# A change to a kernel

A Trainium2 kernel in raw Bass. Each change is traced through the code before it is run; then its result is given, and at the end why.

## The inputs

From the reference program:

~~~python
D_MODEL = 1024
BATCH = 1
SEQ = 512
DEPTH = 1
HEAD_DIM = D_MODEL // 16
RET_HEADS = 8
NSA_HEADS = 8
NSA_KV_GROUPS = 2
HEADS_PER_GROUP = NSA_HEADS // NSA_KV_GROUPS
RET_WIDTH = RET_HEADS * HEAD_DIM
NSA_WIDTH = NSA_HEADS * HEAD_DIM
MIX_WIDTH = RET_WIDTH + NSA_WIDTH
KV_WIDTH = NSA_KV_GROUPS * HEAD_DIM
RET_CHUNK = 128
RET_ROPE_BASE = 10000.0
NSA_ROPE_BASE = 500000.0
ROPE_DIM = HEAD_DIM // 4
CMP_BLOCK = 32
CMP_STRIDE = 16
CMP_HIDDEN = 256
SLC_BLOCK = 64
SLC_TOPK = 16
WINDOW = 512
NSA_QBLK = 64
NEG = -1e30
BIG = 1e9
EPS = 1e-6
SPLITS = (RET_WIDTH, RET_WIDTH, RET_WIDTH, RET_WIDTH, NSA_WIDTH, 6 * KV_WIDTH, 3 * NSA_HEADS, NSA_WIDTH)
PROJ_WIDTH = sum(SPLITS)
CHUNK = 64
HEAD_DIM_2 = 64
H_SB = 8
H_CH = 8
W_SB = H_SB * HEAD_DIM_2
W_CH = H_CH * HEAD_DIM_2
MIX_WIDTH_2 = W_SB + W_CH
LOOKBACK = 8
BAND = (LOOKBACK + 1) * CHUNK
REL_CLIP = 128
Q_BLOCK = 128
D_FF = 2816
PLE_DIM = 256
NEG_INF = -1e30
_drawn_inputs = setup_inputs
def setup_inputs(seed=0):
    out = dict(first_inputs(seed))
    for name, value in second_inputs(seed + 1).items():
        if name != "x":
            out[name + "_2"] = value
    return out
def setup_inputs(seed=0):
    import zlib
    import numpy as np
    out = dict(_drawn_inputs(seed))
    spreads = {}
    factors = {'g_post': 2.729,
     'cmp_pe_k': 8.0,
     'cmp_w1_k': 2.773,
     'cmp_w2_k': 2.838,
     'cmp_pe_v': 4.865,
     'rel_bias_2': 8.0,
     'g_ffn2_pre_2': 2.855,
     'g_ffn2_post_2': 4.161}
    for name, (base, spread) in spreads.items():
        noise = np.random.default_rng([zlib.crc32(name.encode()), seed]).standard_normal(out[name].shape)
        drawn = base * np.exp(spread * noise) if base else spread * noise
        out[name] = __import__('jax').numpy.asarray(drawn.astype(out[name].dtype))
    for name, factor in factors.items():
        out[name] = (out[name] * factor).astype(out[name].dtype)
    return out
~~~

## The kernel

This version passes the check below. Parts that the changes do not touch are left out, as marked.

~~~python
from contextlib import ExitStack
import numpy as np
import concourse.bass as bass
from concourse import mybir
P = 128
SEQ = 512
DM = 1024
KT = DM // P
TT = SEQ // P
HD = 64
NH = 8
FF = 2816
FT = FF // P
# ... lines 14 to 25 left out
F32R = mybir.dt.float32r
BF16 = mybir.dt.bfloat16
I32 = mybir.dt.int32
# ... lines 29 to 36 stand in the diff
SLOTS = 4
ROT, TOK, GATE, CMP = "rot", "tok", "gate", "cmp"
P1_KIND = [ROT] * 8 + [TOK] * 4 + [GATE] * 4 + [ROT] * 4 + [CMP] * 2 + [ROT] * 2 + [TOK] * 4 + [GATE] * 4
def build(nc, a):
    with ExitStack() as ctx:
# ... lines 42 to 45 left out
        OFF_U = OFF_X + 16 * KB
        OFF_RAW = OFF_U + 32 * KB
        OFF_WH = OFF_RAW + 16 * KB
# ... lines 49 to 51 left out
        def at(name, off, shape, dt=F32):
            return nc.alloc_sbuf_tensor_at(name, shape, dt, offset=off)
# ... lines 54 to 58 left out
        Y_U = at("Y_U", OFF_U, [P, KT, SEQ])
        RAW = at("RAW", OFF_RAW, [P, SLOTS, 1024])
        WH = at("WH", OFF_WH, [P, SLOTS, 1024], F32R)
        WL = at("WL", OFF_RAW, [P, SLOTS, 1024], F32R)
        def hb(name, kb, shape, dt=F32):
            return at(name, OFF_H + kb * KB, shape, dt)
        HH = hb("HH", 0, [P, FT, SEQ], F32R)
        HL = hb("HL", 44, [P, FT, SEQ], F32R)
# ... lines 67 to 84 left out
        KCF = hb("KCF", 59, [P, 4, 32])
        KPH, KPL = hb("KPH", 48, [P, 4, P], F32R), hb("KPL", 50, [P, 4, P], F32R)
        SCT = at("SCT", OFF_U + 4 * KB, [P, 2, SEQ])
        HIDT = hb("HIDT", 62, [P, 2, 2, 62])
        SCB = at("SCB", OFF_U, [P, TT, NH, 32])
        QAH, QAL = hb("QAH", 0, [P, 4, SEQ], F32R), hb("QAL", 8, [P, 4, SEQ], F32R)
        KAH, KAL = hb("KAH", 16, [P, 4, SEQ], F32R), hb("KAL", 24, [P, 4, SEQ], F32R)
        VAH, VAL = hb("VAH", 32, [P, 4, SEQ], F32R), hb("VAL", 40, [P, 4, SEQ], F32R)
        QBH, QBL = hb("QBH", 48, [P, 4, SEQ], F32R), hb("QBL", 56, [P, 4, SEQ], F32R)
        KBH, KBL = hb("KBH", 64, [P, 4, SEQ], F32R), hb("KBL", 72, [P, 4, SEQ], F32R)
        VBH, VBL = hb("VBH", 80, [P, 4, SEQ], F32R), hb("VBL", 88, [P, 4, SEQ], F32R)
        YA, YB = hb("YA", 0, [P, 4, SEQ]), hb("YB", 8, [P, 4, SEQ])
        SQA = hb("SQA", 16, [P, 4, SEQ])
        MBH, MBL = hb("MBH", 16, [P, 4, SEQ], F32R), hb("MBL", 24, [P, 4, SEQ], F32R)
# ... lines 99 to 103 left out
        KEPT_AT = {"p2": (16, 24, 32, 40, 64, 72, 80, 88), "p6": ("w0", "w1", 0, 8, 32, 40, 64, 72),
                   "pg": (16, 24, 48, 56, 64, 72, 80, 88)}
        KEPT = {kb: (hb(f"KEPT_H{kb}", kb, [P, 1024], F32R), hb(f"KEPT_L{kb}", kb + 4, [P, 1024], F32R))
# ... lines 107 to 112 stand in the diff
        FC = [at(f"FC{n}", OFF_T + (4 + 2 * n) * 2 * KB, [P, 16, 2, NC]) for n in range(2)]
        AH = at("AH", OFF_WH, [P, 4, SEQ], F32R)
        AL = at("AL", OFF_WH + 8 * KB, [P, 4, SEQ], F32R)
# ... lines 116 to 122 left out
        def small(name, shape, dt=F32):
            n = int(np.prod(shape[1:])) * (2 if dt == BF16 else 4)
            t = at(name, top[0], shape, dt)
# ... lines 126 to 134 left out
        VECS = small("VECS", [P, 72])
# ... lines 136 to 149 left out
        V_F1PRE, V_F1POST, V_MPRE, V_MPOST = 40, 48, 56, 64
        VEC2 = small("VEC2", [P, 32])
        V2_F2PRE, V2_F2POST, V2_PLE, V2_SB, V2_BAND = 0, 8, 16, 24, 28
        B = [nc.alloc_psum_tensor(f"B{n}", [P, SEQ], F32) for n in range(8)]
        def sem(name):
            return ctx.enter_context(nc.semaphore(name))
        raw_here = [sem(f"raw_here{n}") for n in range(SLOTS)]
# ... lines 157 to 159 left out
        x_again, w1_here, decay_here, w2_here = sem("x_again"), sem("w1_here"), sem("decay_here"), sem("w2_here")
        bias_here, ple_here, out_done = sem("bias_here"), sem("ple_here"), sem("out_done")
        w_hi, w_lo, mm = sem("w_hi"), sem("w_lo"), sem("mm")
# ... lines 163 to 172 left out
            def mark(self, ins):
                self.n += 1
                ins.then_inc(self.sem, 1)
                return ins
        def wait(eng, s, value):
            if value > 0:
                eng.wait_ge(*((s.sem, s.base + value) if isinstance(s, Event) else (s, value)))
        uses, last = {}, {}
        def use(phase, index, bank, event, value):
            uses[phase, index] = (bank, last.get(bank))
            last[bank] = (event, value)
        def plan_banks():
            n, gates = 0, 0
            for d in range(32):
                if P1_KIND[d] == ROT:
                    use("p1", d, n % 3, E["q_copy"], P1_ROT[d] + 1)
                elif P1_KIND[d] == GATE:
                    gates += 1
                    use("p1", d, n % 3, E["gates"], gates)
                elif P1_KIND[d] == CMP:
                    use("p1", d, n % 3, E["k_flat"], 8 * (d - 20 + 1))
                n += P1_KIND[d] != TOK
            for first, up, down, t, n0 in (("p2", "f1", "d1", 0, 0), ("p6", "f2", "d2", 4, FT)):
                if first == "p6":
                    for n in range(16):
                        use("p5", n, n % 4, E["p5_q"], n + 1)
                for n in range(16):
                    use(first, n, n % 4, E["y_copy"], 8 * t + n + 1)
# ... lines 201 to 208 stand in the diff
                use("pg", n, n % 4, E["pl_s"], n + 1)
        def mm3(out, lh, ll, rh, rl, start, stop, **kw):
            nc.tensor.matmul(out, lh, rh, start=start, stop=False, **kw)
            nc.tensor.matmul(out, lh, rl, start=False, stop=False, **kw)
            return nc.tensor.matmul(out, ll, rh, start=False, stop=stop, **kw)
        E = {n: Event(n) for n in (
            "silu_c converted ada_dot shift x_n gain_cols x_sq angle sines x_stats x_rms x_rstd u_t u_hi u_lo "
            "y_copy y_sq y_sum y_st y_rms y_rstd y_t x_new nu_hi nu_lo n_sq n_sum n_st n_rms n_rstd half "
# ... lines 217 to 222 left out
            "pt_hi pt_lo ep pl_s".split())}
        pl_y, at_x, at_m, at_hi, at_lo = (Event(n) for n in "pl_y at_x at_m at_hi at_lo".split())
        f_g, f_s, f_u, f_h, f_hh, f_hl = (sem(n) for n in "f_g f_s f_u f_h f_hh f_hl".split())
        NSA = {n: Event("nsa_" + n) for n in "s max exp rec sc tr hi lo pv".split()}
        BAND = {n: Event("", NSA[n], 16 if n == "pv" else 64) for n in "s max exp rec sc tr hi lo pv".split()}
        SBN = {n: Event("sbn_" + n) for n in "y sq st std rec m hi lo".split()}
        BDN = {n: Event("", SBN[n], {"y": 8, "std": 1, "rec": 1}.get(n, 4)) for n in "y sq st std rec m hi lo".split()}
# ... lines 230 to 233 left out
        P1_ROT = {d: r for r, d in enumerate(d for d in range(32) if P1_KIND[d] == ROT)}
        ROT_HI = ([(QRH[:, j, :], 1.0) for j in range(4)] + [(KRH[:, j, :], 1.0) for j in range(4)]
# ... lines 236 to 240 left out
        P5_LO = [W[:, j, :] for W in (QAL, KAL, QBL, KBL) for j in range(4)]
        P5_SCALE = ([SCALE] * 4 + [1.0] * 4) * 2
# ... lines 243 to 251 stand in the diff
            return 1536 if kj == 0 else (h % 2) * 768 + {3: 0, 2: P, 1: 3 * P}[kj]
        def pair_rows(h):
            return slice(64 * (h % 2), 64 * (h % 2) + 64)
        def nsa_unit(h, kind, i):
            g, j, L = h // 4, h % 4, (i + 1) * P
            rows, cols = slice(64 * g, 64 * g + 64), slice(i * P, (i + 1) * P)
            o = slice(kind * P + g * HD, kind * P + (g + 1) * HD)
# ... lines 259 to 262 left out
        def band_unit(h, i):
            L = (i + 1) * P
            rows, cols = slice(64 * (h % 2), 64 * (h % 2) + 64), slice(i * P, (i + 1) * P)
            o = slice(h * HD, (h + 1) * HD)
# ... lines 267 to 271 left out
        BAND_UNITS = [band_unit(h, i) for h in range(NH) for i in range(TT)]
        block = ctx.enter_context(nc.Block())
# ... lines 274 to 281 stand in the diff
                             rows.rearrange("(m p) k -> p m k", p=P)).then_inc(ada_here[n], 16)
            sp.dma_start(CROW[:, :], a["c"].partition_broadcast(P)).then_inc(c_here, 16)
            sp.dma_start(VECS[:, :], a["vecs"]).then_inc(vecs_here, 16)
            for k in range(2):
                sp.dma_start(X[:, 4 * k:4 * k + 4, :],
# ... lines 287 to 294 left out
            for c in range(2, SLOTS):
# ... lines 296 to 298 left out
            for d in range(SLOTS, N_DENSE):
                if d - SLOTS in PHASE_OF:
                    sp.wait_ge(w_lo, d - SLOTS + 1)
                else:
                    sp.wait_ge(mm, d - SLOTS + 1)
                load(d, d % SLOTS)
            for t in (8, 9):
                for k in range(KT):
                    wait(sp, E["x_new"], 8 * t + k + 1)
                    sp.dma_start(a["out"][k * P:(k + 1) * P, cols_of(t)], X[:, k, cols_of(t)]).then_inc(out_done, 16)
            sp.wait_ge(out_done, 16 * 2 * KT)
        @block.gpsimd
        def _(pool):
# ... lines 312 to 330 left out
            pool.wait_ge(mm, D_P2)
# ... lines 332 to 339 left out
            for k in range(2):
                fetch(X[:, 4 * k:4 * k + 4, :], a["x"][4 * k * P:(4 * k + 4) * P].rearrange("(k p) n -> p k n", p=P), x_again)
            def sum_y(t, k):
                h = cols_of(t)
# ... lines 344 to 348 left out
            def sum_n(t, k):
                h, c = cols_of(t), t
# ... lines 351 to 355 left out
            def sums(t, order):
                for who, k in order:
                    if who == "y":
                        sum_y(t + 1, k)
                    else:
# ... lines 361 to 367 stand in the diff
            for k in range(1, 7):
# ... lines 369 to 375 stand in the diff
            fetch(BIAS[:, :, :], a["bias"], bias_here)
            def drop_later(tile, done):
# ... lines 378 to 389 left out
            sums(4, SHORT)
            for k in range(1, 7):
                sum_n(5, k)
            pool.wait_ge(mm, D_D2)
            wait(pool, f_hl, 44)
# ... lines 395 to 399 left out
        def _(act):
            chain = Chain(act, "act_chain")
            def f(out, in_, func, **kw):
                return nc.scalar.activation(out, in_, func, **kw)
            def table_set(which):
                nc.scalar.add_instruction(mybir.InstLoadActFuncSet(
                    name=nc.get_next_instruction_name(), engine=mybir.EngineType.Activation, ins=[], outs=[],
                    act_func_set_id=which))
# ... lines 408 to 414 stand in the diff
                if m >= 2:
                    wait(act, E["y_sum"], 6 * t + max(1, m - 2))
                E["y_sq"].mark(f(T[8 + m % 2][:, cols_of(t)], src, ACT.Square))
            def y_out(t, m, bank, Y):
                y_square(t, m, bank[:, cols_of(t)])
                E["y_copy"].mark(f(Y[:, m, cols_of(t)], bank[:, cols_of(t)], ACT.Copy))
            def y_rms(t):
                wait(act, E["y_st"], 2 * t + 2)
                E["y_rms"].mark(f(T[7][:, cols_of(t)], B[4][:, cols_of(t)], ACT.Sqrt, scale=1.0 / DM, bias=EPS))
            def n_rms(t):
                wait(act, E["n_st"], 2 * t + 2)
                E["n_rms"].mark(f(T[6][:, cols_of(t)], B[5][:, cols_of(t)], ACT.Sqrt, scale=1.0 / DM, bias=EPS))
            def next_hi(t, k, scale):
                h = cols_of(t)
                wait(act, E["x_new"], 8 * t + k + 1)
                if scale is None:
                    E["nu_hi"].mark(f(UH[:, k, h], X[:, k, h], ACT.Copy))
                    return
                E["nu_hi"].mark(f(UH[:, k, h], X[:, k, h], ACT.Copy, scale=scale[:, k:k + 1]))
                c = t
                if k >= 2:
                    wait(act, E["n_sum"], 6 * c + max(1, k - 2))
                E["n_sq"].mark(f(T[2 + k % 2][:, h], X[:, k, h], ACT.Square))
# ... lines 438 to 440 left out
            def rms(bank, tile):
                wait(act, E["x_stats"], KT)
                E["x_rms"].mark(f(tile[:, :], bank[:, :], ACT.Sqrt, scale=1.0 / DM, bias=EPS))
# ... lines 444 to 471 left out
            for d in range(32):
                if d + 2 < 32:
                    hi_of_weights(d + 2)
                act.wait_ge(mm, d + 1)
                kind = P1_KIND[d]
                bank = B[uses["p1", d][0]] if kind != TOK else None
# ... lines 478 to 488 left out
                if d and P1_KIND[d - 1] == ROT:
                    r = P1_ROT[d - 1]
                    wait(act, E["q_rot"], r + 1)
                    dst, scale = ROT_HI[r]
# ... lines 493 to 526 left out
            def softmax_units(units, tag, finish):
                N = len(units)
                for n in range(N + 9):
# ... lines 530 to 535 left out
                    if 3 <= n < N + 3:
# ... lines 537 to 541 left out
                        tag["hi"].mark(f(dst, PT_BANK[u % 2][:, 0:(i + 1) * P].rearrange("p (b q) -> p b q", q=P), ACT.Copy))
                    finish(n)
            def nsa_finish(n):
                if n == 65:
                    hi_of_weights(32)
                    hi_of_weights(33)
                if n >= 13 and (n - 13) % 8 == 0:
# ... lines 549 to 551 left out
                    at_x.mark(f(T[10 + (h // 2) % 2][pair_rows(h), :], B[h % 2][0:HD, :], ACT.Copy))
                if n >= 23 and (n - 23) % 16 == 0:
                    p = (n - 23) // 16
                    wait(act, at_m, p + 1)
                    at_hi.mark(f(UH[:, 4 + p, :], T[10 + p % 2][:, :], ACT.Copy))
            softmax_units(NSA_UNITS, NSA, nsa_finish)
            def project_out(phase, d0, t, scale, up):
                table_set(SQRT_SET)
# ... lines 560 to 566 stand in the diff
                    act.wait_ge(mm, d0 + m + 1)
                    if m == 0:
                        hi_of_weights(up)
                        hi_of_weights(up + 1)
                    elif m < 3:
                        hi_of_weights(up + m + 1)
# ... lines 573 to 583 stand in the diff
                    if j >= 2:
                        hi_of_weights(d0 + j + 2)
                    if j % 2 == 0:
                        act.wait_ge(f_g, n0 + j // 2 + 1)
                        f(T[2 + j // 2][:, :], T[j // 2][:, :], ACT.Silu).then_inc(f_s, 1)
                    else:
                        act.wait_ge(f_h, n0 + j // 2 + 1)
                        f(HH[:, j // 2, :], T[5][:, :], ACT.Copy).then_inc(f_hh, 1)
                c4 = d0 // 4
                with act.Fori(1, 11) as i:
                    for j in range(4):
                        nxt = (j + 2) % 4
                        act.wait_ge(raw_here[nxt], i * 16 + 16 * (c4 + 1 + (j >= 2)))
                        f(WH[:, nxt, :], RAW[:, nxt, :], ACT.Copy).then_inc(w_hi, 1)
                        if j % 2 == 0:
                            act.wait_ge(f_g, i * 2 + (n0 + j // 2 + 1))
                            f(T[2 + j // 2][:, :], T[j // 2][:, :], ACT.Silu).then_inc(f_s, 1)
# ... lines 601 to 631 stand in the diff
                d = D_P5 + c
                if 2 <= c < 22:
                    hi_of_weights(d + 2)
                if P5_KIND[c] == TOK:
                    if c % 4 == 3:
                        act.wait_ge(mm, d + 1)
                        wait(act, E["rt"], 1)
                        VH = VAH if c < 12 else VBH
                        for t in range(TT):
                            E["p5_vhi"].mark(f(VH[:, t, :], B[4 + t][:, :], ACT.Copy, scale=RT[:, t:t + 1]))
                else:
                    wait(act, E["p5_q"], n + 1)
                    E["p5_hi"].mark(f(P5_HI[n], T[n % 2][:, :], ACT.Copy))
                    n += 1
            def head_out(tag, h, Y, done, count):
                p = h // 2
                wait(act, done, count)
                tag["y"].mark(f(Y[pair_rows(h), p, :], B[h % 2][0:HD, :], ACT.Copy))
                if h % 2 == 1:
                    wait(act, tag["y"], h + 1)
                    tag["sq"].mark(f(SQA[:, p, :], Y[:, p, :], ACT.Square))
            def heads_rms(tag, bank, tile):
# ... lines 654 to 657 left out
                tag["hi"].mark(f(MH[:, p, :], tiles[p % 2][:, :], ACT.Copy))
            table_set(EXP_LN_SET)
            for n in range(32 + 6):
# ... lines 661 to 678 left out
                if 1 <= n <= 32:
# ... lines 680 to 684 left out
                    E["sb_sph"].mark(f(SPH[:, o:o + L], SP_RING[u % 4][:, 0:L], ACT.Copy))
# ... lines 686 to 691 left out
            def band_finish(n):
                if n == 32:
                    table_set(SQRT_SET)
                if n == 33:
                    wait(act, BAND["pv"], 7)
                    hi_of_weights(D_P6)
                    hi_of_weights(D_P6 + 1)
# ... lines 699 to 703 left out
            head_out(BDN, 7, YB, BAND["pv"], 8)
            heads_rms(BDN, B[3], T[10])
            for p in range(4):
# ... lines 707 to 725 stand in the diff
                    wait(act, pl_y, n)
                    y_square(8 + u // 8, u % 8, YE[:, u % 8, cols_of(8 + u // 8)])
                if n < 16:
                    m, t = n % 8, 8 + n // 8
# ... lines 730 to 736 stand in the diff
                    E["pl_s"].mark(f(T[m % 2][:, cols_of(t)], B[uses["pg", n][0]][:, cols_of(t)], ACT.Sigmoid))
                if n == 9:
                    y_rms(8)
            y_rms(9)
        @block.vector
        def _(dve):
            chain = Chain(dve, "dve_chain")
            v = nc.vector
            tt, ts, stt = v.tensor_tensor, v.tensor_scalar, v.scalar_tensor_tensor
            def lo_of_weights(d):
# ... lines 747 to 753 stand in the diff
                wait(dve, E["x_rms"], 1)
                E["x_rstd"].mark(v.reciprocal(tile[:, :], tile[:, :]))
                wait(dve, E["x_rstd"], 1)
            def y_rstd(t):
                wait(dve, E["y_rms"], t + 1)
                E["y_rstd"].mark(v.reciprocal(T[7][:, cols_of(t)], T[7][:, cols_of(t)]))
                wait(dve, E["y_rstd"], t + 1)
            def n_rstd(t):
                c = t
                wait(dve, E["n_rms"], c + 1)
                E["n_rstd"].mark(v.reciprocal(T[6][:, cols_of(t)], T[6][:, cols_of(t)]))
            def next_u(t, n, Y, gain, scale, last_stage=False):
                h = cols_of(t)
                if n < KT:
                    wait(dve, E["x_new"], 8 * t + n - 3)
                    E["y_t"].mark(tt(T_RING[n % 4][:, h], Y[:, n, h], T[7][:, h], ALU.mult))
                if 1 <= n <= KT:
                    k = n - 1
                    wait(dve, E["y_t"], 8 * t + k + 1)
                    E["x_new"].mark(stt(X[:, k, h], T_RING[k % 4][:, h], gain[:, k:k + 1], X[:, k, h], ALU.mult, ALU.add))
                if n >= 2 and not last_stage:
                    k = n - 2
                    wait(dve, E["nu_hi"], 8 * t + k + 1)
                    if scale is None:
                        E["nu_lo"].mark(tt(UL[:, k, h], X[:, k, h], UH[:, k, h], ALU.subtract))
                    else:
                        E["nu_lo"].mark(stt(UL[:, k, h], X[:, k, h], scale[:, k:k + 1], UH[:, k, h], ALU.mult, ALU.subtract))
# ... lines 781 to 823 left out
            for d in range(32):
# ... lines 825 to 833 left out
                if kind == CMP:
                    dve.wait_ge(mm, d + 1)
                    kv = d - 20
                    bank = B[uses["p1", d][0]]
# ... lines 838 to 934 left out
            def softmax_units(units, tag, finish):
                N = len(units)
                for n in range(N + 9):
# ... lines 938 to 941 left out
                    if 4 <= n < N + 4:
# ... lines 943 to 945 left out
                        wait(dve, tag["hi"], u + 1)
                        tag["lo"].mark(tt((AL, AL2)[e % 2][:, 0:i + 1, cols],
                                          PT_BANK[u % 2][:, 0:(i + 1) * P].rearrange("p (b q) -> p b q", q=P),
                                          (AH, AH2)[e % 2][:, 0:i + 1, cols], ALU.subtract))
# ... lines 950 to 954 left out
            def nsa_finish(n):
                if n == 66:
                    lo_of_weights(32)
                    lo_of_weights(33)
# ... lines 959 to 962 left out
                if n >= 23 and (n - 23) % 16 == 0:
                    p = (n - 23) // 16
                    wait(dve, at_hi, p + 1)
                    at_lo.mark(tt(UL[:, 4 + p, :], T[10 + p % 2][:, :], UH[:, 4 + p, :], ALU.subtract))
            softmax_units(NSA_UNITS, NSA, nsa_finish)
# ... lines 968 to 982 stand in the diff
                for j in range(4):
                    if j >= 2:
                        lo_of_weights(d0 + j + 2)
                    at_n = n0 + j // 2 + 1
                    dve.wait_ge(mm, d0 + j + 1)
                    if j % 2 == 0:
                        tt(T[j // 2][:, :], B[j][:, :], T[6][:, :], ALU.mult).then_inc(f_g, 1)
                    else:
# ... lines 991 to 995 left out
                        tt(HL[:, j // 2, :], T[5][:, :], HH[:, j // 2, :], ALU.subtract).then_inc(f_hl, 1)
                        dve.wait_ge(f_hl, at_n)
                with dve.Fori(1, 11) as i:
                    for j in range(4):
                        nxt = (j + 2) % 4
                        dve.wait_ge(w_hi, i * 4 + (d0 + j + 3))
                        tt(WL[:, nxt, :], RAW[:, nxt, :], WH[:, nxt, :], ALU.subtract).then_inc(w_lo, 1)
                        at_n = n0 + j // 2 + 1
                        dve.wait_ge(mm, i * 4 + (d0 + j + 1))
                        if j % 2 == 0:
                            tt(T[j // 2][:, :], B[j][:, :], T[6][:, :], ALU.mult).then_inc(f_g, 1)
                        else:
# ... lines 1008 to 1010 left out
                            tt(T[5][:, :], T[4][:, :], T[2 + j // 2][:, :], ALU.mult).then_inc(f_h, 1)
                            dve.wait_ge(f_hh, i * 2 + at_n)
# ... lines 1013 to 1041 stand in the diff
            for c in range(24):
                d = D_P5 + c
                if 2 <= c < 22:
                    lo_of_weights(d + 2)
# ... lines 1046 to 1049 left out
                if P5_KIND[c] == TOK:
                    if c % 4 == 3:
                        VH, VL = (VAH, VAL) if c < 12 else (VBH, VBL)
                        for t in range(TT):
                            wait(dve, E["p5_vhi"], (0 if c < 12 else 4) + t + 1)
                            E["p5_vlo"].mark(stt(VL[:, t, :], B[4 + t][:, :], RT[:, t:t + 1], VH[:, t, :],
                                                 ALU.mult, ALU.subtract))
                else:
                    dve.wait_ge(mm, d + 1)
                    wait(dve, E["p5_lo"], n - 1)
                    q = stt(T[n % 2][:, :], B[uses["p5", n][0]][:, :], P5_SCALE[n], T[6][:, :], ALU.mult, ALU.mult)
                    E["p5_q"].mark(q)
                    wait(dve, E["p5_hi"], n + 1)
                    E["p5_lo"].mark(tt(P5_LO[n], T[n % 2][:, :], P5_HI[n], ALU.subtract))
# ... lines 1064 to 1091 left out
            def heads_scaled(tag, p, Y, gain, tile, tiles):
                wait(dve, tag["lo"], p - 1)
                tag["m"].mark(stt(tiles[p % 2][:, :], Y[:, p, :], VEC2[:, gain + p:gain + p + 1], tile[:, :], ALU.mult, ALU.mult))
            def heads_lo(tag, p, tiles, MH, ML):
                wait(dve, tag["hi"], p + 1)
                tag["lo"].mark(tt(ML[:, p, :], tiles[p % 2][:, :], MH[:, p, :], ALU.subtract))
            def band_finish(n):
                if n == 34:
                    lo_of_weights(D_P6)
                    lo_of_weights(D_P6 + 1)
# ... lines 1102 to 1114 left out
                    heads_lo(BDN, p - 1, T[4:6], MBH, MBL)
            project_out(D_P6, 4, VECS[:, V_MPOST:V_MPOST + 8], VEC2[:, V2_F2PRE:V2_F2PRE + 8], D_F2)
# ... lines 1117 to 1129 stand in the diff
                if n < 3:
                    lo_of_weights(D_PG + 5 + n)
                wait(dve, E["pl_s"], n + 1)
                pl_y.mark(tt(YE[:, m, h], EP[:, m, h], T[m % 2][:, h], ALU.mult))
                if n == 9:
                    y_rstd(8)
                if 10 <= n < 16:
                    next_u(8, n - 10, YE, PLE_GAIN, None, last_stage=True)
            for n in range(6, KT + 1):
                next_u(8, n, YE, PLE_GAIN, None, last_stage=True)
            y_rstd(9)
            for n in range(KT + 1):
                next_u(9, n, YE, PLE_GAIN, None, last_stage=True)
        @block.tensor
        def _(pe):
            mat = nc.tensor.matmul
            def stats(k, bank):
                wait(pe, E["x_sq"], k + 1)
                E["x_stats"].mark(mat(bank[:, :], ONES, SQ[:, k % 2, :], start=(k == 0), stop=(k == KT - 1)))
            def y_stats(t):
                h = cols_of(t)
                wait(pe, E["y_sum"], 6 * t + 6)
                E["y_st"].mark(mat(B[4][:, h], ONES, T[7][:, h], start=True, stop=False))
                wait(pe, E["y_sq"], 8 * t + KT)
                E["y_st"].mark(mat(B[4][:, h], ONES, T[9][:, h], start=False, stop=True))
            def n_stats(t):
                h, c = cols_of(t), t
                wait(pe, E["n_sum"], 6 * c + 6)
                E["n_st"].mark(mat(B[5][:, h], ONES, T[4][:, h], start=True, stop=False))
                wait(pe, E["n_sq"], 8 * c + KT)
                E["n_st"].mark(mat(B[5][:, h], ONES, T[3][:, h], start=False, stop=True))
            def keep_clock(n, operand, bank):
                for _ in range(n):
                    mat(bank[:, :], operand[:, 0:P], operand, start=True, stop=True)
            def first_input(k, after=False):
                if not after:
                    if k == 4:
                        keep_clock(16, WH[:, 0, 0:SEQ], B[7])
                    wait(pe, E["u_lo"], k + 1)
            def wtile(W, d, n, width=P):
                return W[:, d % SLOTS, n * width:(n + 1) * width]
            def bank_of(phase, n):
                bank, freed = uses[phase, n]
                if freed is not None:
                    wait(pe, *freed)
                return B[bank]
            def feature_chunk(d, out, uh, ul, each=None):
                pe.wait_ge(w_lo, d + 1)
# ... lines 1178 to 1183 left out
                ins.then_inc(mm, 1)
                if each is not None:
                    each(KT, True)
            def half_chunk(d, out, uh, ul, t, done, ready=None, between=None):
                h = cols_of(t)
                hi, lo = kept_weights(*PHASE_OF[d]) if d in PHASE_OF else (WH[:, d % SLOTS, :], WL[:, d % SLOTS, :])
                pe.wait_ge(w_lo, d + 1)
                for k in range(KT):
# ... lines 1192 to 1195 left out
                    ks = slice(k * P, (k + 1) * P)
                    ins = mm3(out[:, h], hi[:, ks], lo[:, ks], uh(k)[:, h], ul(k)[:, h], k == 0, k == KT - 1)
                if done is mm:
                    ins.then_inc(mm, 1)
# ... lines 1200 to 1203 left out
            def token_chunk(d, q, N):
                pe.wait_ge(w_lo, d + 1)
# ... lines 1206 to 1211 left out
                ins.then_inc(mm, 1)
# ... lines 1213 to 1314 left out
            def softmax_units(units, tag, before_pv, finish):
                N = len(units)
                for n in range(N + 9):
# ... lines 1318 to 1326 left out
                    if 3 <= n < N + 3:
                        u = n - 3
                        wait(pe, tag["sc"], u + 1)
                        wait(pe, tag["lo"], u - 1)
# ... lines 1331 to 1334 left out
                    if n >= 8 and n % 4 == 0 and (n - 8) // 4 < N // 4:
# ... lines 1336 to 1339 left out
                        wait(pe, tag["lo"], 4 * e + 4)
                        for b in range(TT):
                            ins = mm3(B[h % 2][0:HD, b * P:], *x["v"](b), (AH, AH2)[e % 2][:, b, b * P:],
                                      (AL, AL2)[e % 2][:, b, b * P:], b == 0 and not started, b == TT - 1,
                                      skip_group_check=True)
                        tag["pv"].mark(ins)
                    finish(n)
            def nsa_before(e, h):
                if e % 2 == 0:
                    wait(pe, at_x, h - 1)
                    mat(B[h % 2][0:HD, :], BD[:, h // 4, h % 4, :], PTC[:, h // 4, :], start=True, stop=False,
                        skip_group_check=True)
# ... lines 1352 to 1356 left out
            def project_out(phase, d0, t, uh, ul, first=None):
                for m in range(8):
                    half_chunk(d0 + m, bank_of(phase, m), uh, ul, t, E["half"], ready=first if m == 0 else None)
                for m in range(8):
                    half_chunk(d0 + m, bank_of(phase, 8 + m), uh, ul, t + 1, mm,
                               between=(lambda: y_stats(t)) if m == 0 else None)
            def mlp_up(phase, d0, n0, t):
                for j in range(4):
# ... lines 1365 to 1367 left out
                    half_chunk(d0 + j, bank_of(phase, j), *u_in, t, None, between=between,
                               ready=u_ready(t) if j == 0 else None)
                n_stats(t)
                for j in range(4):
                    half_chunk(d0 + j, B[j], *u_in, t + 1, mm, ready=u_ready(t + 1) if j == 0 else None)
                    if j == 1:
                        n_stats(t + 1)
                with pe.Fori(1, 11) as i:
                    for j in range(4):
                        pe.wait_ge(w_lo, i * 4 + (d0 + j + 1))
                        pe.wait_ge((f_g, f_u)[j % 2], i * 2 + (n0 + j // 2 - 1))
                        for k in range(KT):
# ... lines 1380 to 1401 stand in the diff
                        lambda k: MRL[:, k, :] if k < 4 else UL[:, k, :])
            mlp_up("f1", D_F1, 0, 0)
            mlp_down("d1", D_D1, 2, 0)
# ... lines 1405 to 1410 stand in the diff
                    n_stats(3)
            n = 4
            for c in range(4, 24):
                d = D_P5 + c
# ... lines 1415 to 1420 left out
                else:
                    out = bank_of("p5", n)
                    feature_chunk(d, out, *u_in)
                    n += 1
                if c == 5:
                    wait(pe, E["n_rstd"], 4)
# ... lines 1427 to 1429 left out
            def heads_stats(tag, p, bank):
                wait(pe, tag["sq"], p + 1)
                tag["st"].mark(mat(bank[:, :], ONES, SQA[:, p, :], start=(p == 0), stop=(p == 3)))
            for n in range(32 + 7):
# ... lines 1434 to 1457 left out
                if n >= 7:
# ... lines 1459 to 1463 left out
                    E["sb_pv"].mark(mm3(B[h % 2][0:HD, kj * P:], VAH[:, kj, o], VAL[:, kj, o],
                                        AH[:, u % 4, 0:SEQ - P * kj], AL[:, u % 4, 0:SEQ - P * kj], kj == 3, kj == 0,
                                        skip_group_check=True))
# ... lines 1467 to 1480 left out
            wait(pe, SBN["lo"], 4)
            wait(pe, BDN["std"], 1)
            wait(pe, BDN["y"], 8)
            project_out("p6", D_P6, 4, lambda k: (MAH if k < 4 else MBH)[:, k % 4, :], lambda k: (MAL if k < 4 else MBL)[:, k % 4, :],
                        first=lambda k: None if k < 4 else wait(pe, BDN["lo"], k - 3))
# ... lines 1486 to 1488 left out
            for c in range(2):
                d = D_PP + c
                pe.wait_ge(w_lo, d + 1)
# ... lines 1492 to 1498 left out
                ins.then_inc(mm, 1)
# ... lines 1500 to 1542 left out
def layout(inp):
# ... lines 1544 to 1555 left out
    pp = inp["w_ple_proj_2"][0].reshape(2, P, 2, 4, P).transpose(2, 1, 3, 0, 4).reshape(2, P, 1024)
    stream = np.concatenate([
# ... lines 1558 to 1598 left out
~~~

## The check

Each version is built for the chip and then run in the instruction-level simulator with its race detector on. The run must end, and the outputs must be finite and agree with the reference within bounds. A version can fail by a data race, a semaphore race, a deadlock, NaN or inf, wrong values, a read of memory that it has not written, or a refusal by the build. The simulator fills memory that was never written with NaN and refuses most reads of bytes that still belong to an earlier tile.

## Change 1, to the kernel above

~~~diff
--- before.py
+++ after.py
@@ -29,8 +29,9 @@
 ALU = mybir.AluOpType
 ACT = mybir.ActivationFunctionType
 AX = mybir.AxisListType
-D_P1, D_P2, D_F1, D_D1, D_P5, D_P6, D_F2, D_D2, D_PP, D_PG = 0, 32, 40, 84, 132, 156, 164, 208, 256, 258
-N_DENSE = 266
+D_P1, D_P2, D_F1, D_D1, D_P5, D_P6, D_F2, D_D2, D_PP, D_PG = 0, 32, 40, 84, 108, 132, 140, 184, 208, 210
+N_DENSE = 218
+TAIL = (FT - 16) * P
 HALF = SEQ // 2
 ADA = 24
 ADA_GROUP = 4
@@ -107,6 +108,9 @@
                 for kb in (0, 8, 16, 24, 32, 40, 48, 56, 64, 72, 80, 88)}
         for n in range(2):
             KEPT[f"w{n}"] = tuple(at(f"KEPT_W{n}{part}", OFF_WH + (2 * n + part) * 4 * KB, [P, 1024], F32R) for part in range(2))
+        TAIL_AT = (0, 3, 6, 9, 12, 16, 19, 22)
+        TAIL_H = [hb(f"TAIL_H{m}", kb, [P, TAIL], F32R) for m, kb in enumerate(TAIL_AT)]
+        TAIL_L = [hb(f"TAIL_L{m}", kb + 44, [P, TAIL], F32R) for m, kb in enumerate(TAIL_AT)]
         EP = hb("EP", 0, [P, KT, SEQ])
         YE = hb("YE", 32, [P, KT, SEQ])
         T = [at(f"T{n}", OFF_T + n * 2 * KB, [P, SEQ]) for n in range(12)]
@@ -201,8 +205,8 @@
                 for j in range(4):
                     use(up, j, j, None, 0)
                     last[j] = ((f_g, f_u)[j % 2], n0 + FT)
-                for n in range(16):
-                    use(down, n, n % 4, E["y_copy"], 8 * (t + 2) + n + 1)
+                for m in range(8):
+                    use(down, m, (m + 4) % 8, E["y_copy"], 8 * (t + 3) + m + 1)
             for m in range(8):
                 use("pp", m, m % 4, E["ep"], m + 1)
             for n in range(16):
@@ -243,9 +247,9 @@
         def cols_of(t):
             return slice(HALF * (t % 2), HALF * (t % 2) + HALF)
         def kept_weights(phase, m):
-            return KEPT[KEPT_AT[phase][m]]
+            return (TAIL_H[m], TAIL_L[m]) if phase in ("d1", "d2") else KEPT[KEPT_AT[phase][m]]
         PHASE_OF = {}
-        for phase, d0 in (("p2", D_P2), ("p6", D_P6), ("pg", D_PG)):
+        for phase, d0 in (("p2", D_P2), ("d1", D_D1 + 16), ("p6", D_P6), ("d2", D_D2 + 16), ("pg", D_PG)):
             for m in range(8):
                 PHASE_OF[d0 + m] = (phase, m)
         def sb_slot(h, kj):
@@ -274,8 +278,13 @@
         @block.sync
         def _(sp):
             def load(d, slot):
-                c = d - 24 * (d >= D_D1 + 24) - 24 * (d >= D_D2 + 24)
-                sp.dma_start(RAW[:, slot, :], a["stream"][c]).then_inc(raw_here[slot], 16)
+                for d0 in (D_D1, D_D2):
+                    if d0 <= d < d0 + 24:
+                        part, m = divmod(d - d0, 8)
+                        w = TAIL if part == 2 else 1024
+                        sp.dma_start(RAW[:, slot, 0:w], a["stream"][d0 + 3 * m + part, :, 0:w]).then_inc(raw_here[slot], 16)
+                        return
+                sp.dma_start(RAW[:, slot, :], a["stream"][d]).then_inc(raw_here[slot], 16)
             def load_ada(n):
                 rows = a["w_ada"][n * ADA_GROUP * P:(n + 1) * ADA_GROUP * P]
                 sp.dma_start(WADA[:, n * ADA_GROUP:(n + 1) * ADA_GROUP, :],
@@ -361,7 +370,6 @@
                         sum_n(t, k)
             SHORT = [("y", 1), ("y", 2), ("n", 1), ("y", 3), ("n", 2), ("y", 4), ("n", 3), ("n", 4), ("y", 5),
                      ("n", 5), ("n", 6), ("y", 6)]
-            LONG = [("n", k) for k in range(1, 4)] + [("y", 1)] + [("n", k) for k in range(4, 7)] + [("y", k) for k in range(2, 7)]
             for k in range(1, 7):
                 sum_y(0, k)
             sums(0, SHORT)
@@ -369,7 +377,7 @@
                 sum_n(1, k)
             for k in range(1, 7):
                 sum_y(2, k)
-            sums(2, LONG)
+            sums(2, SHORT)
             for k in range(1, 7):
                 sum_n(3, k)
             pool.wait_ge(mm, D_P6)
@@ -408,7 +416,11 @@
             def hi_of_weights(d):
                 act.wait_ge(raw_here[d % SLOTS], 16 * (d // SLOTS + 1))
                 if d in PHASE_OF:
-                    f(kept_weights(*PHASE_OF[d])[0][:, :], RAW[:, d % SLOTS, :], ACT.Copy).then_inc(w_hi, 1)
+                    phase, m = PHASE_OF[d]
+                    hi = kept_weights(phase, m)[0]
+                    if phase in ("d1", "d2"):
+                        act.wait_ge(mm, d - m - (8 if m < 5 else 0))
+                    f(hi[:, :], RAW[:, d % SLOTS, 0:hi.shape[1]], ACT.Copy).then_inc(w_hi, 1)
                 else:
                     f(WH[:, d % SLOTS, :], RAW[:, d % SLOTS, :], ACT.Copy).then_inc(w_hi, 1)
             def y_square(t, m, src):
@@ -560,7 +572,7 @@
                 for m in range(8):
                     if m + 2 < 8:
                         hi_of_weights(d0 + m + 2)
-                    wait(act, E["half"], 8 * (t // 4) + m + 1)
+                    wait(act, E["half"], 4 * t + m + 1)
                     y_out(t, m, B[uses[phase, m][0]], Y_H)
                 y_rms(t)
                 for m in range(8):
@@ -573,11 +585,12 @@
                     y_out(t + 1, m, B[uses[phase, 8 + m][0]], Y_H)
                     for k in ((), (), (0,), (1, 2), (3, 4), (5, 6), (7,), ())[m]:
                         next_hi(t, k, scale)
-                n_rms(t)
                 y_rms(t + 1)
             def mlp_up(d0, n0, t, scale):
                 for k in range(KT):
                     next_hi(t, k, scale)
+                    if k == 3:
+                        n_rms(t - 1)
                 n_rms(t)
                 table_set(SILU_SET)
                 for j in range(4):
@@ -601,31 +614,37 @@
                         else:
                             act.wait_ge(f_h, i * 2 + (n0 + j // 2 + 1))
                             f(HH[:, i * 2 + j // 2, :], T[5][:, :], ACT.Copy).then_inc(f_hh, 1)
-            def mlp_down(phase, d0, t, scale):
+            def mlp_down(d0, t, scale):
                 table_set(SQRT_SET)
-                for c in range(48):
+                for c in range(16):
                     hi_of_weights(d0 + c + 2)
-                    if phase == "d2" and c == 8:
+                    if scale is None and c == 8:
                         act.wait_ge(ple_here, 16)
                         E["pt_hi"].mark(f(PTH[:, :, :], PLT[:, :, :], ACT.Copy))
-                    if c % 3 == 2:
-                        act.wait_ge(mm, d0 + c + 1)
-                        y_out(t + c // 24, c // 3 % 8, B[uses[phase, c // 3][0]], Y_U)
-                    if c == 24:
-                        y_rms(t)
-                    if 27 <= c < 35:
-                        next_hi(t, c - 27, scale)
-                    if c == 37 and scale is not None:
-                        n_rms(t)
+                for m in range(8):
+                    if m + 2 < 8:
+                        hi_of_weights(d0 + 16 + m + 2)
+                    wait(act, E["half"], 4 * t + m + 1)
+                    y_out(t, m, B[(m + 4) % 8], Y_U)
+                hi_of_weights(d0 + 24)
+                y_rms(t)
+                hi_of_weights(d0 + 25)
+                for m in range(8):
+                    act.wait_ge(mm, d0 + 16 + m + 1)
+                    y_out(t + 1, m, B[(m + 4) % 8], Y_U)
+                    for k in ((), (0,), (1,), (2, 3), (4,), (5, 6), (7,), ())[m]:
+                        next_hi(t, k, scale)
             project_out("p2", D_P2, 0, VECS[:, V_F1PRE:V_F1PRE + 8], D_F1)
             mlp_up(D_F1, 0, 1, VECS[:, V_F1PRE:V_F1PRE + 8])
-            mlp_down("d1", D_D1, 2, VECS[:, V_MPRE:V_MPRE + 8])
+            mlp_down(D_D1, 2, VECS[:, V_MPRE:V_MPRE + 8])
+            y_rms(3)
             hi_of_weights(D_P5 + 2)
-            y_rms(3)
             for k in range(KT):
                 next_hi(3, k, VECS[:, V_MPRE:V_MPRE + 8])
                 if k == 1:
                     hi_of_weights(D_P5 + 3)
+                if k == 4:
+                    n_rms(2)
             n_rms(3)
             n = 0
             for c in range(24):
@@ -707,19 +726,17 @@
                 heads_hi(BDN, p, T[4:6], MBH)
             project_out("p6", D_P6, 4, VEC2[:, V2_F2PRE:V2_F2PRE + 8], D_F2)
             mlp_up(D_F2, 22, 5, VEC2[:, V2_F2PRE:V2_F2PRE + 8])
-            mlp_down("d2", D_D2, 6, None)
-            hi_of_weights(D_PG)
-            hi_of_weights(D_PG + 1)
-            for c in range(2):
-                act.wait_ge(mm, D_PP + c + 1)
-                for m in range(4 * c, 4 * c + 4):
-                    E["ep"].mark(f(EP[:, m, :], B[uses["pp", m][0]][:, :], ACT.Copy))
-                    if m == 0:
-                        y_rms(7)
+            mlp_down(D_D2, 6, None)
+            y_rms(7)
             for k in range(KT):
+                if k < 5:
+                    hi_of_weights(D_PG + k)
                 next_hi(7, k, None)
-                if k % 2 == 1 and k < 7:
-                    hi_of_weights(D_PG + 2 + k // 2)
+                if k in (1, 5):
+                    c = k // 4
+                    act.wait_ge(mm, D_PP + c + 1)
+                    for m in range(4 * c, 4 * c + 4):
+                        E["ep"].mark(f(EP[:, m, :], B[uses["pp", m][0]][:, :], ACT.Copy))
             for n in range(17):
                 if n >= 1:
                     u = n - 1
@@ -730,7 +747,7 @@
                     if n < 3:
                         hi_of_weights(D_PG + 5 + n)
                     if n < 8:
-                        wait(act, E["half"], 16 + n + 1)
+                        wait(act, E["half"], 32 + n + 1)
                     else:
                         act.wait_ge(mm, D_PG + m + 1)
                     wait(act, pl_y, n - 1)
@@ -747,7 +764,7 @@
                 dve.wait_ge(w_hi, d + 1)
                 if d in PHASE_OF:
                     hi, lo = kept_weights(*PHASE_OF[d])
-                    tt(lo[:, :], RAW[:, d % SLOTS, :], hi[:, :], ALU.subtract).then_inc(w_lo, 1)
+                    tt(lo[:, :], RAW[:, d % SLOTS, 0:hi.shape[1]], hi[:, :], ALU.subtract).then_inc(w_lo, 1)
                 else:
                     tt(WL[:, d % SLOTS, :], RAW[:, d % SLOTS, :], WH[:, d % SLOTS, :], ALU.subtract).then_inc(w_lo, 1)
             def rstd(tile):
@@ -968,15 +985,17 @@
             def project_out(d0, t, gain, scale, up):
                 for m in range(2, 8):
                     lo_of_weights(d0 + m)
+                if t == 0:
+                    dve.wait_ge(x_again, 32)
                 y_rstd(t)
                 for n in range(KT + 2):
                     next_u(t, n, Y_H, gain, scale)
                     if n < 8 and n % 2 == 0:
                         lo_of_weights(up + n // 2)
-                n_rstd(t)
                 y_rstd(t + 1)
                 for n in range(KT + 2):
                     next_u(t + 1, n, Y_H, gain, scale)
+                n_rstd(t)
                 n_rstd(t + 1)
                 wait(dve, E["n_rstd"], t + 2)
             def mlp_up(d0, n0):
@@ -1013,29 +1032,29 @@
                             tt(HL[:, i * 2 + j // 2, :], T[5][:, :], HH[:, i * 2 + j // 2, :], ALU.subtract).then_inc(f_hl, 1)
                             dve.wait_ge(f_hl, i * 2 + at_n)
             def mlp_down(d0, t, gain, scale):
-                for c in range(48):
+                for c in range(22):
                     lo_of_weights(d0 + c + 2)
                     if scale is None and c == 8:
                         wait(dve, E["pt_hi"], 1)
                         E["pt_lo"].mark(tt(PTL[:, :, :], PLT[:, :, :], PTH[:, :, :], ALU.subtract))
-                    if c == 25:
-                        y_rstd(t)
-                    if 26 <= c < 36:
-                        next_u(t, c - 26, Y_U, gain, scale)
-                    if c == 38 and scale is not None:
-                        n_rstd(t)
+                lo_of_weights(d0 + 24)
+                y_rstd(t)
+                for n in range(KT + 2):
+                    next_u(t, n, Y_U, gain, scale)
+                    if n == 2:
+                        lo_of_weights(d0 + 25)
             wait(dve, E["gate_cols"], 1)
-            dve.wait_ge(x_again, 32)
             project_out(D_P2, 0, GC, VECS[:, V_F1PRE:V_F1PRE + 8], D_F1)
             mlp_up(D_F1, 0)
             chain.done(ts(SC[:, :], VECS[:, V_F1POST:V_F1POST + 8], 0.5, None, ALU.mult))
             mlp_down(D_D1, 2, SC, VECS[:, V_MPRE:V_MPRE + 8])
+            y_rstd(3)
             lo_of_weights(D_P5 + 2)
-            y_rstd(3)
             for n in range(KT + 2):
                 next_u(3, n, Y_U, SC, VECS[:, V_MPRE:V_MPRE + 8])
                 if n == 3:
                     lo_of_weights(D_P5 + 3)
+            n_rstd(2)
             n_rstd(3)
             wait(dve, E["n_rstd"], 4)
             n = 0
@@ -1117,13 +1136,11 @@
             mlp_up(D_F2, 22)
             chain.done(ts(SC[:, :], VEC2[:, V2_F2POST:V2_F2POST + 8], 0.5, None, ALU.mult))
             mlp_down(D_D2, 6, SC, None)
-            lo_of_weights(D_PG)
-            lo_of_weights(D_PG + 1)
             y_rstd(7)
             for n in range(KT + 2):
                 next_u(7, n, Y_U, SC, None)
-                if n >= 3 and n % 2 == 1 and n < 9:
-                    lo_of_weights(D_PG + 2 + (n - 3) // 2)
+                if n < 5:
+                    lo_of_weights(D_PG + n)
             PLE_GAIN = VEC2[:, V2_PLE:V2_PLE + 8]
             for n in range(16):
                 m, h = n % 8, cols_of(n // 8)
@@ -1380,22 +1397,31 @@
                             ins = mm3(B[j][:, :], wtile(WH, j, k), wtile(WL, j, k), UH[:, k, :], UL[:, k, :], k == 0, k == KT - 1)
                         ins.then_inc(mm, 1)
             def mlp_down(phase, d0, t, hidden):
+                wait(pe, E["y_rms"], t)
+                wait(pe, E["n_rms"], t - t // 8 * 2)
+                for part in range(2):
+                    for m in range(8):
+                        d = d0 + 8 * part + m
+                        pe.wait_ge(w_lo, d + 1)
+                        out = bank_of(phase, m) if part == 0 else B[(m + 4) % 8]
+                        if m == 0:
+                            pe.wait_ge(f_hl, hidden + 8 * part + 8)
+                        for k in range(8):
+                            ins = mm3(out[:, :], wtile(WH, d, k), wtile(WL, d, k), HH[:, 8 * part + k, :], HL[:, 8 * part + k, :],
+                                      part == 0 and k == 0, False, skip_group_check=True)
+                        ins.then_inc(mm, 1)
+                pe.wait_ge(f_hl, hidden + FT)
                 for n in range(16):
-                    out = bank_of(phase, n)
-                    h = cols_of(n // 8)
-                    for part in range(3):
-                        d = d0 + 3 * n + part
-                        pe.wait_ge(w_lo, d + 1)
-                        if n == 0:
-                            pe.wait_ge(f_hl, hidden + min(8 * part + 8, FT))
-                        for k in range(8 * part, min(8 * part + 8, FT)):
-                            ins = mm3(out[:, h], wtile(WH, d, k % 8), wtile(WL, d, k % 8), HH[:, k, h], HL[:, k, h],
-                                      k == 0, k == FT - 1)
-                        ins.then_inc(mm, 1)
-                        if n == 8 and part == 0:
+                    m, h = n % 8, cols_of(n // 8)
+                    hi, lo = kept_weights(phase, m)
+                    pe.wait_ge(w_lo, d0 + 16 + m + 1)
+                    for k in range(FT - 16):
+                        ks = slice(k * P, (k + 1) * P)
+                        if n == 8 and k == 5:
                             y_stats(t)
-                        if n == 12 and part == 0 and phase == "d1":
-                            n_stats(t)
+                        ins = mm3(B[(m + 4) % 8][:, h], hi[:, ks], lo[:, ks], HH[:, 16 + k, h], HL[:, 16 + k, h],
+                                  False, k == FT - 17, skip_group_check=True)
+                    E["half"].mark(ins) if n < 8 else ins.then_inc(mm, 1)
             wait(pe, at_lo, 4)
             wait(pe, E["gn_lo"], 4)
             project_out("p2", D_P2, 0, lambda k: MRH[:, k, :] if k < 4 else UH[:, k, :],
@@ -1405,6 +1431,7 @@
             for j in range(4):
                 half_chunk(D_P5 + j, bank_of("p5", j), *u_in, 2, None, ready=u_ready(2) if j == 0 else None,
                            between=(lambda: y_stats(3)) if j == 0 else None)
+            n_stats(2)
             for j in range(4):
                 half_chunk(D_P5 + j, B[j], *u_in, 3, mm, ready=u_ready(3) if j == 0 else None)
                 if j == 1:
~~~

### Trace

1. Hunks in order.
- Constants: `D_P5` becomes 108, then 132, 140, 184, 208, 210; `N_DENSE` 218; `TAIL` 768.
- `TAIL_H`, `TAIL_L`: eight 3 KiB tiles each, at kb 0..24 and kb 44..68 of the H area.
- `plan_banks`: down phases take banks `(m + 4) % 8`, freed at `y_copy` 8*(t+3)+m+1.
- `kept_weights`, `PHASE_OF`: add the last 8 chunks of each down phase.
- `load`: reorders the stream and shortens part 2 to 768 columns.
- Pool: `sums(2, LONG)` becomes SHORT.
- ACT: `hi_of_weights` waits on mm for tails; `half` targets change; `n_rms` moves; `mlp_down` and the PP/PG section are rewritten.
- DVE: narrower `lo_of_weights`; `x_again` wait and `n_rstd` moved; `mlp_down` and the PG preload rewritten.
- PE: `mlp_down` becomes two full-width parts plus a split tail; `n_stats(2)` moves into P5.

2. Stream and slots. For d0=84, d=84 reads stream row 84, d=85 row 87, d=92 row 85, d=100 row 86 with 768 columns. All stay in 84..107. The starts 84, 108, 132, 140, 184 and 208 are multiples of 4, so `raw_here` counts hold. On ACT the hi chunks go d0+2..d0+17, d0+18..23, d0+24, d0+25, then 110, 111 after d1, or 210..214 and 215..217 after d2. DVE keeps the same order. No chunk is missed.

3. Do the tails overwrite live hidden data? HH is 0..44 KiB with 2 KiB per k. Tails 0..4 lie at 0..15 KiB, inside HH 0..7, read by part 0. `act.wait_ge(mm, d - m - 8)` gives d0+8, the end of part 0. Tails 5..7 lie at 16..25 KiB and wait for d0+16, the end of part 1. HL has the same offsets, and DVE follows through w_hi. The tail matmuls read HH 16..21 at 32..44 KiB, untouched. Closed.

4. WH reuse: `hi_of_weights(d0+24)` writes slot 0, last used by d0+12. ACT has waited for eight `half` increments, which PE issues after all of part 1. Loading d0+16 into RAW slot 0 waits mm >= d0+13, and loading d0+20 waits w_lo >= d0+17. Both can be reached.

5. Semaphore counts. `half` is marked 8 times each in p2, d1, p6, d2 and then pg: ACT waits from 4*t, which is 0, 8, 16, 24, then 32. These agree. PE enters d1 with y_rms >= 2 and n_rms >= 2, and d2 with 6 and 6. y_rms(0..5) and n_rms(0..5) supply both.

6. Could SHORT deadlock in d1? ACT's second loop runs y0; y1,n0; y2,n1; y3,n2,n3; y4,n4; y5,n5,n6; y6,n7; y7. Pool's order is y1,y2,n1,y3,n2,y4,n3,n4,y5,n5,n6,y6. n2 needs n_sum 1, which needs y2 and n1, already issued. n4 needs 2, from n2. n6 needs 4, from n4. n7 needs 5, reached after y5 and n5. y7 needs y_sum 5, reached. The bodies of `sum_y` and `sum_n` are left out, but the printed waits show no cycle.

7. Moved `n_rms`: n_rms(0) now comes at k == 3 of next_hi(1,k). It needs `n_stats(0)` on PE, which follows four half chunks whose weights were prepared in `project_out`. `n_stats(1)` needs n_sum 12 before its first write of B5, and that needs n_sq 15, issued after n_rms(0), so B5 remains ordered. In P5, n_rms(2) at k == 4 likewise precedes the last n_sq of t=3.

8. PSUM accumulation in the new down phase. Part 0 at m=0 takes B[4]; `part == 0 and k == 0` starts over all 512 columns and all later matmuls pass start False. Part 1 adds k=8..15. Tail n=0 finishes B[4] columns 0:256; tail n=8 is to finish columns 256:512. Until n=8 ends, B[4][:, 256:512] holds a live partial sum and depends on its written bits.

9. What else writes B[4] meanwhile? `if n == 8 and k == 5: y_stats(t)` stands before the k=5 `mm3`. With t=2, cols_of(2) is 0:256, and `y_stats` issues `mat(B[4][:, h], ONES, T[7][:, h], start=True, stop=False)`. Is the left half still needed? It waits y_sq 8t+8, which ACT issues after y_copy of m=0, and w_lo d0+24 also came after that copy. The data bytes overwritten on the left are free.

10. Does start=True touch only those columns? The Trainium skill on PSUM says `first_mm` clears the written bits of the whole 2 KiB bank over the quadrants written, keeping data; a later matmul without it overwrites where the bit is clear. The ONES matmul writes all 128 partitions. So the bits of B[4][:, 256:512] are cleared after k=0..4 were added, and the second stats matmul sets only columns 0:256.

11. The next instruction is `mm3(B[4][:, 256:512], ..., False, k == FT - 17)` at k=5, hidden tile 21. PE matmuls land in program order. Its first matmul finds clear bits and overwrites the sum of tiles 0..20; the other two add. Only tile 21 out of 22 survives for output features 0..127 of tokens 256..511. `skip_group_check=True` changes no arithmetic. The same happens in d2 with t=6.

12. Does anything repair it? ACT waits mm >= d0+17 and copies `B[(m + 4) % 8]` with m=0 into Y_U and squares it. The truncated features enter the norm and then X through `next_u`. Nothing recomputes them. The values are finite and plainly different; d2 feeds the output directly.

13. A second matter at that spot: y_rms(t) reads B[4][:, 0:256] after y_st, while PE goes straight on to write B[4][:, 256:512]. Nothing orders them, and the skill's PSUM page counts a shared bank and quadrant as a collision. Likewise, y_copy(t,7) reading B3 has no wait from PE's n=15. The bytes are disjoint; whether the race detector reports this depends on bank-level checking, which the printed text leaves unsettled.

14. PG section: KEPT "pg" tiles at 16..32 and 48..96 KiB are written after ACT waited mm d0+24, so all tail reads are over. EP at 0..16 KiB is written after the same wait. Closed.

15. Weighing: memory reuse, counts and queue orders hold. The start=True of `y_stats` inside the open B[4] group destroys a partial sum on every schedule. The bank overlap at the same place is a possible earlier report as a race, but less certain. The forecast is wrong values.

Verdict before the run: it gives wrong values (chance of passing: 5 in 100).

### Result

The version failed with a data race.

~~~text
PsumBankConflict: PSUM bank conflict (core 0): Activation READ(B4) and the earlier PE WRITE(B4) both use PSUM bank 4, partitions 0-31, and nothing orders them: the earlier instruction is PE instruction #4012 and engine Activation is only synchronized with PE instructions through #4009.
Prior Instruction I-10001 :  PE Matmult out=[dt.float32@B4_set+256:[[512, 128], [1, 256]]] in=[dt.float32r@HH_58_set+11008:[[11264, 128], [1, 256]], dt.float32r@TAIL_L0_150_set+640:[[768, 128], [1, 128]]] start_tensor_calc=False stop_tensor_calc=True tile_size=(128, 128) tile_position=(0, 0)  update:S[mm]++1
Current Instruction I-2386 : ACT Activation wait:S[y_st]>=6 out=[dt.float32@T7_167_set:[[512, 128], [1, 256]]] in=[dt.float32@B4_set:[[512, 128], [1, 256]], 0.000001, 0.0009765625, 0] func=ActivationFunctionType.Sqrt  update:S[y_rms]++1
~~~

## Trying a fix

Step 13 found this fault: `y_rms(2)`, I-2386, waits for `y_st` 6, which covers PE through #4009. It reads B4 while #4012, the last k=5 matmul of n=8, writes B4 columns 256:512. Steps 10, 11 and 13 also name the cleared bits and B3, mended here too.

~~~diff
--- before.py
+++ after.py
@@ -628,9 +628,10 @@
                     y_out(t, m, B[(m + 4) % 8], Y_U)
                 hi_of_weights(d0 + 24)
-                y_rms(t)
                 hi_of_weights(d0 + 25)
                 for m in range(8):
                     act.wait_ge(mm, d0 + 16 + m + 1)
                     y_out(t + 1, m, B[(m + 4) % 8], Y_U)
+                    if m == 0:
+                        y_rms(t)
                     for k in ((), (0,), (1,), (2, 3), (4,), (5, 6), (7,), ())[m]:
                         next_hi(t, k, scale)
@@ -1418,5 +1419,6 @@
                     for k in range(FT - 16):
                         ks = slice(k * P, (k + 1) * P)
-                        if n == 8 and k == 5:
+                        if n == 10 and k == 0:
+                            wait(pe, E["y_copy"], 8 * (t + 1) + 1)
                             y_stats(t)
                         ins = mm3(B[(m + 4) % 8][:, h], hi[:, ks], lo[:, ks], HH[:, 16 + k, h], HL[:, 16 + k, h],
~~~

Both halves of B4 are finished and copied before `y_stats(t)` starts there, and PE leaves B4 alone until after `y_rms(t)`. The `y_copy` wait also orders n=13 to 15 after the first-half copies; n=8 and 9 follow theirs through `w_lo`. ACT needs only n=8 for that copy, so no cycle appears. The risk is a later fault in P5 or the PG section, partly behind left-out lines; passing is likelier than not. Chance of passing: 77 in 100.

The patched version passed the check.

The run confirms the reported pair is gone and the simulated values agree; the patched version was not run on a chip. It tests no part alone, so which part orders B3 and which part cures the cleared bits rest on the code. The patch cures the fault. It gives up running `y_stats(t)` inside n=8 and `y_rms(t)` beside that chunk: both now come after the first second-half copy. That PE leaves B4 alone until after `y_rms(t)` rests partly on left-out lines.

## Why change 1 failed

The rule that decides is in the message and on the Trainium skill's PSUM page: accesses by two engines need an order per bank and quadrant, even when their columns are disjoint. Before the change the down phases used `n % 4`, banks 0 to 3, so bank 4 held only statistics during them.

A chip would be harmed: the skill gives status 1004 and wrong reads if the accesses overlap in time. Independently, `start=True` loses the open sum on every schedule; no run took that to a comparison.

The trace in hindsight. Step 13 found the reported pair exactly, then left it open: "whether the race detector reports this depends on bank-level checking". Step 15 ranked it below the lost sum. The check runs a race detector, and the skill page cited in step 13 already counts bank and quadrant; that the detector applies this rule is shown by the message, not by the printed text of the check. Printed code shows no PE wait between `y_stats(t)` and the k=5 `mm3`, so the missing order was certain, not schedule-dependent. Wrong values need a run that reaches the comparison; a conflict stops it earlier.

Steps 10 and 11 hold by the skill page, though no run shows them. The other pair in step 13 also holds: at n=15 PE writes B3 after a wait for y_sq 8t+8, which ACT marks before y_copy(t,7). The patched version orders it through the wait for y_copy 8*(t+1)+1 at n=10.

To carry over. When accumulators move onto a PSUM bank that another step uses for statistics, list every write and read of that bank by bank and quadrant, not columns, and find the wait between each pair on different engines. Check too that no `start=True` falls inside an open sum there; an unordered pair stops this check before values are compared.
